# A change to a kernel

A Trainium2 kernel in Tile. Each change is traced through the code before it is run; then its result is given, and at the end why.

## The inputs

From the reference program:

~~~python
D_MODEL = 1024
BATCH = 1
SEQ = 512
DEPTH = 1
DEC_BATCH = 1
DEC_SEQ = 512
PAST_LEN = 128
N_HEADS = 16
N_KV_HEADS = 4
HEAD_DIM = 64
Q_PER_KV = N_HEADS // N_KV_HEADS
WINDOW = 128
BLOCK = 128
N_BUCKETS = 32
MAX_DISTANCE = 128
ATTN_Q = N_HEADS * HEAD_DIM
ATTN_KV = N_KV_HEADS * HEAD_DIM
NEG_INF = -1e30
SSM_WIDTH = D_MODEL
SSM_GROUP = 16
SSM_GROUPS = SSM_WIDTH // SSM_GROUP
SSM_STATE = 64
N_DIR = 2
DT_MIN = 0.001
DT_MAX = 0.1
D_FF = 4 * D_MODEL
EPS = 1e-6
IN_SPLITS = (ATTN_Q, ATTN_Q + ATTN_KV, ATTN_Q + 2 * ATTN_KV,
             ATTN_Q + 2 * ATTN_KV + SSM_WIDTH,
             ATTN_Q + 2 * ATTN_KV + SSM_WIDTH + D_MODEL)
IN_COLS = ATTN_Q + 2 * ATTN_KV + SSM_WIDTH + 2 * D_MODEL
kernel_name = "hybrid_s5_window_gqa_encoder"
_drawn_inputs = setup_inputs
def setup_inputs(seed: int = 0) -> dict:
    key = jax.random.key(seed)
    ks = jax.random.split(key, 24)
    nrm = jax.random.normal
    f32 = jnp.float32
    G, P, C = SSM_GROUPS, SSM_STATE, SSM_GROUP
    lam_im_base = jnp.broadcast_to(jnp.pi * jnp.arange(P, dtype=f32), (DEPTH, N_DIR, G, P))
    return {
        "x_prompt": nrm(ks[0], (BATCH, SEQ, D_MODEL), f32),
        "x_sample": nrm(ks[1], (DEC_BATCH, DEC_SEQ, D_MODEL), f32),
        "rel_table": 0.2 * nrm(ks[2], (N_BUCKETS, N_HEADS), f32),
        "ln1": 1.0 + 0.02 * nrm(ks[3], (DEPTH, D_MODEL), f32),
        "w_in": nrm(ks[4], (DEPTH, D_MODEL, IN_COLS), f32) * D_MODEL ** -0.5,
        "q_gain": 1.0 + 0.02 * nrm(ks[5], (DEPTH, HEAD_DIM), f32),
        "k_gain": 1.0 + 0.02 * nrm(ks[6], (DEPTH, HEAD_DIM), f32),
        "sink": 0.5 * nrm(ks[7], (DEPTH, N_HEADS), f32),
        "lam_re": -0.5 + 0.01 * nrm(ks[8], (DEPTH, N_DIR, G, P), f32),
        "lam_im": lam_im_base + 0.01 * nrm(ks[9], (DEPTH, N_DIR, G, P), f32),
        "log_dt": jax.random.uniform(ks[10], (DEPTH, N_DIR, G), f32,
                                     math.log(DT_MIN), math.log(DT_MAX)),
        "b_re": nrm(ks[11], (DEPTH, N_DIR, G, P, C), f32) * (2.0 * C) ** -0.5,
        "b_im": nrm(ks[12], (DEPTH, N_DIR, G, P, C), f32) * (2.0 * C) ** -0.5,
        "c_re": nrm(ks[13], (DEPTH, N_DIR, G, C, P), f32) * (2.0 * P) ** -0.5,
        "c_im": nrm(ks[14], (DEPTH, N_DIR, G, C, P), f32) * (2.0 * P) ** -0.5,
        "d_skip": nrm(ks[15], (DEPTH, SSM_WIDTH), f32),
        "w_glu": nrm(ks[16], (DEPTH, D_MODEL, D_MODEL), f32) * D_MODEL ** -0.5,
        "b_glu": 0.01 * nrm(ks[17], (DEPTH, D_MODEL), f32),
        "w_out": nrm(ks[18], (DEPTH, D_MODEL, D_MODEL), f32) * D_MODEL ** -0.5,
        "ln2": 1.0 + 0.02 * nrm(ks[19], (DEPTH, D_MODEL), f32),
        "w_up": nrm(ks[20], (DEPTH, D_MODEL, D_FF), f32) * D_MODEL ** -0.5,
        "w_down": nrm(ks[21], (DEPTH, D_FF, D_MODEL), f32) * D_FF ** -0.5,
    }
def setup_inputs(seed=0):
    import zlib
    import numpy as np
    out = dict(_drawn_inputs(seed))
    spreads = {}
    factors = {'rel_table': 4.861,
     'ln1': 8.0,
     'q_gain': 8.0,
     'k_gain': 8.0,
     'sink': 8.0,
     'lam_re': 64.0,
     'lam_im': 19.862,
     'log_dt': 160.856,
     'b_re': 38.84,
     'b_im': 39.208,
     'c_re': 37.603,
     'c_im': 39.056,
     'b_glu': 64.0,
     'ln2': 8.66}
    for name, (base, spread) in spreads.items():
        noise = np.random.default_rng([zlib.crc32(name.encode()), seed]).standard_normal(out[name].shape)
        drawn = base * np.exp(spread * noise) if base else spread * noise
        out[name] = __import__('jax').numpy.asarray(drawn.astype(out[name].dtype))
    for name, factor in factors.items():
        out[name] = (out[name] * factor).astype(out[name].dtype)
    return out
~~~

## The kernel

This version passes the check below. Parts that the changes do not touch are left out, as marked.

~~~python
import itertools
import math
from contextlib import ExitStack
import numpy as np
import concourse.bass as bass
import concourse.tile as tile
from concourse import mybir
from concourse.masks import make_identity
from concourse._compat import with_exitstack
F32 = mybir.dt.float32
F32R = mybir.dt.float32r
I32 = mybir.dt.int32
# ... lines 13 to 15 left out
P = 128
D = 1024
SEQ = 512
NTOK = 1024
NT = NTOK // P
KT = D // P
NSEQ = 2
HALF = 512
CB = 256
N_HEADS = 16
N_KV = 4
G = 4
HD = 64
BLOCK = 128
NB = SEQ // BLOCK
# ... lines 31 to 34 left out
GROUPS = 64
STATE = 64
CH = 16
T = 8
NCHUNK = SEQ // T
SB = 8
SI = 4
SG = 4
SH = 2
# ... lines 44 to 55 left out
def hybrid_layer(ctx, tc, x, rel, onehot, ln1, w_qkv, w_ug, vectors, lam, coefs, w_glu, w_out, ln2,
                 w_up, w_down, out):
    nc = tc.nc
    V, S, PE, GP, SP = nc.vector, nc.scalar, nc.tensor, nc.gpsimd, nc.sync
    DRAM, PSUM = bass.MemoryType.DRAM, bass.MemoryType.PSUM
    const = ctx.enter_context(tc.tile_pool(name="const", bufs=1))
    small = ctx.enter_context(tc.tile_pool(name="small", bufs=4))
    dram = ctx.enter_context(tc.tile_pool(name="dram", bufs=1, space=DRAM))
    front = ExitStack()
    ps_acc = front.enter_context(tc.tile_pool(name="ps_acc", bufs=3, space=PSUM))
    ps_s = front.enter_context(tc.tile_pool(name="ps_s", bufs=2, space=PSUM))
    ps_t = front.enter_context(tc.tile_pool(name="ps_t", bufs=2, space=PSUM))
    ps_o = front.enter_context(tc.tile_pool(name="ps_o", bufs=1, space=PSUM))
    opers = ExitStack()
    def acc():
        return ps_acc.tile([P, 512], F32, tag="acc", name="acc")
    def tps():
        return ps_t.tile([P, 512], F32, tag="tps", name="tps")
# ... lines 74 to 81 stand in the diff
    ga_scr = dram.tile([KT, P, NTOK], F32, name="ga_scr")
    gs_scr = dram.tile([KT, P, NTOK], F32, name="gs_scr")
    mix_scr = dram.tile([KT, P, NTOK], F32, name="mix_scr")
    x1_scr = dram.tile([NTOK, D], F32, name="x1_scr")
    a_scr = dram.tile([7, P, NPAIR, HALF], F32, name="a_scr")
    rs_scr = dram.tile([NSEQ, N_HEADS, HALF], F32, name="rs_scr")
    line_one = dram.tile([N_HEADS, LINE], F32, name="line_one")
    line_scr = dram.tile([N_HEADS, P, LINE], F32, name="line_scr")
    ident = const.tile([P, P], F32, name="ident")
    make_identity(nc, ident)
    neg_half = const.tile([P, 16], F32, name="neg_half")
# ... lines 93 to 95 left out
    bglu_sb, gain_q, gain_k, nsink = [vec[:, a:b] for a, b in ((0, 8), (8, 9), (9, 10), (10, 26))]
    dd = vec[:, 26:58].rearrange("p (x g) -> p x g", g=2)
    def load_column(src, sub):
        hi = cpool.tile([P, KT, P], F32R, tag="c_hi", name="c_hi")
        lo = cpool.tile([P, KT, P], F32R, tag="c_lo", name="c_lo")
        for i in range(2):
            sl = slice(i * KT // 2, (i + 1) * KT // 2)
            raw = cpool.tile([P, KT // 2, P], F32, tag="c_raw", name="c_raw")
            SP.dma_start(raw, src[:, sl, :])
            S.copy(hi[:, sl, :], raw)
            sub(lo[:, sl, :], raw, hi[:, sl, :].bitcast(F32))
        return hi, lo
    def normed_rows(xt, gain_bc, pool):
        junk = pool.tile([P, D], F32, tag="rn_x", name="rn_junk")
        ss = small.tile([P, 1], F32, tag="ss", name="ss")
        S.activation(junk, xt, AF.Square, scale=D ** -0.5, accum_out=ss)
        rs = small.tile([P, 1], F32, tag="rs", name="rs")
        GP.tensor_scalar_add(ss, ss, EPS)
        GP.tensor_tensor(rs, ss, neg_half[:, 0:1], op=ALU.pow)
        xn = pool.tile([P, D], F32, tag="rn_xn", name="rn_xn")
        V.scalar_tensor_tensor(xn, xt, rs, gain_bc, op0=ALU.mult, op1=ALU.mult)
        return xn
    def turn_rows(xn, kq, dst_hi, dst_lo, col):
        ps = tps()
        for i in range(4):
            kk = kq * 4 + i
            PE.transpose(ps[:, i * P:(i + 1) * P], xn[:, kk * P:(kk + 1) * P], ident)
        psv = ps.rearrange("p (k t) -> p k t", k=4)
        h = dst_hi[:, kq * 4:kq * 4 + 4, col:col + P]
        S.copy(h, psv)
        V.tensor_sub(dst_lo[:, kq * 4:kq * 4 + 4, col:col + P], psv, h.bitcast(F32))
    def mm3(ps, a, b, first, last):
# ... lines 128 to 144 stand in the diff
    cpool = cpool_cm.__enter__()
    evp_cm = tc.tile_pool(name="evp", bufs=2)
    evp = evp_cm.__enter__()
    er = cf.tile([P, 9, GROUPS], F32, name="er")
    ei = cf.tile([P, 9, GROUPS], F32, name="ei")
    br_p = cf.tile([P, GROUPS, T], F32, name="br_p")
    bi_p = cf.tile([P, GROUPS, T], F32, name="bi_p")
    fr = cf.tile([P, GROUPS], F32, name="fr")
    fi = cf.tile([P, GROUPS], F32, name="fi")
    es = cf.tile([P, 9, GROUPS], F32, name="es")
    bs_p = cf.tile([P, GROUPS, T], F32, name="bs_p")
    dmask = vec_pad[:, 64:64 + CH]
    lbt = cf.tile([P, 2, SB, 64], F32, name="lbt")
    columns = [("u", U_BLK + c) for c in range(KT)] + [("a", GA_BLK + c) for c in range(KT)] + [("s", GS_BLK + c) for c in range(KT)]
    loaded, key_tiles, sigmoids = [], [], set()
    phase = {"next": 0, "raw": [], "units": 2 * 3 * KT * NSEQ * len(columns) + 3 * KT * NT, "gelu": False}
    def fetch():
# ... lines 162 to 165 left out
        if i < len(columns):
            shape, src = [P, KT // 2, P], w_ug[columns[i][1]]
# ... lines 168 to 170 left out
        phase["raw"] = [cpool.tile(shape, F32, tag="c_raw", name="c_raw") for _ in range(2)]
        for b, raw in enumerate(phase["raw"]):
            SP.dma_start(raw, src[:, b * shape[1]:(b + 1) * shape[1], :])
    def split(b):
        if not phase["raw"]:
            return
        raw = phase["raw"].pop(0)
        k, n = raw.shape[1:]
        if b == 0:
            loaded.append([cpool.tile([P, 2 * k, n], F32R, tag=tag, name=tag) for tag in ("c_hi", "c_lo")])
        hi, lo = [q[:, b * k:(b + 1) * k, :] for q in loaded[-1]]
# ... lines 182 to 185 left out
    def products(w, s, finish, splits=False):
        ps = acc()
        for n in range(3 * KT):
            k, p = divmod(n, 3)
            wi, hi = [(0, 0), (0, 1), (1, 0)][p]
# ... lines 191 to 198 left out
        dst = evp.tile([P, NTOK], F32, tag="ev", name="up" if kind == "u" else "sg")
# ... lines 200 to 214 left out
    def key_products():
        for t in range(NT):
            if t % 4 == 0:
                key_tiles.append(evp.tile([P, 4, N_KV, HD], F32, tag="ev", name="keys"))
            kt = key_tiles[-1][:, t % 4]
            ps = acc()[:, 0:CB]
            for n in range(3 * KT):
                k, p = divmod(n, 3)
                hi, lo = loaded[len(columns) + k // 4]
# ... lines 224 to 239 left out
    def fillers():
        (one, store_one), (two, store_two) = column(0), column(1)
        yield from one[0]
        for _ in range(8):
# ... lines 244 to 249 left out
        for i in range(2, len(columns)):
            parts, store = column(i)
# ... lines 252 to 264 left out
    order.enter_context(tc.manual_schedule(engines={mybir.EngineType.PE, mybir.EngineType.Pool}))
    with tc.tile_pool(name="xin", bufs=2, reuse_waits="tile") as xin, tc.tile_pool(name="ssmc", bufs=1) as sc:
# ... lines 267 to 299 left out
        ps = ps_o.tile([P, 512], F32, tag="po", name="line")
# ... lines 301 to 331 left out
        S.activation(sh, ang, AF.Sin, scale=0.5)
# ... lines 333 to 341 left out
        for n in (1, 2, 4):
            a, b = slice(1, n + 1), slice(n + 1, 2 * n + 1)
            tr, ti = [t[:, n:n + 1, :].to_broadcast([P, n, GROUPS]) for t in (pr, pi)]
            t1, t2 = tm1[:, 0:n], tm2[:, 0:n]
# ... lines 346 to 374 left out
    with tc.tile_pool(name="hst", bufs=1) as hp:
# ... lines 376 to 384 left out
        with tc.tile_pool(name="ssmt", bufs=2) as sp:
            def tables(c):
# ... lines 387 to 405 left out
                for q in range(SB // SG):
                    g0 = c * SB + q * SG
# ... lines 408 to 470 left out
                V.tensor_mul(dg, dv[:, :, None].to_broadcast([P, SB // 2, CH]),
                             dmask[:, None, :].to_broadcast([P, SB // 2, CH]))
                V.tensor_add(ks[:, :, 8, :], ks[:, :, 8, :], dg)
                lv = lag_scr[:, gs].rearrange("c (q e g) l n -> e c q g l n", e=2, g=SH)
                for e in range(2):
                    kv = ks[e * 64:(e + 1) * 64].rearrange("p (q g) n c -> p q g n c", g=SH)
                    for q in range(SB // SG):
                        GP.dma_start(lv[e, :, q, :, 8:15, :], kv[0:16, q, :, 0:7, :])
                        GP.dma_start(lv[e, :, q, :, 0:7, :], kv[16:32, q, :, 1:8, :])
                        GP.dma_start(lv[e, :, q, :, 7, :], kv[32:48, q, :, 8, :])
            pull(144)
            for c in range(KT):
                tables(c)
        coef_cm.__exit__(None, None, None)
        for t in range(T):
            GP.dma_start(toep_scr[:, t], lag_scr[:, :, 7 - t:15 - t, :].rearrange("c g l n -> c g (l n)"))
        with tc.tile_pool(name="ssmo", bufs=2) as sp:
            def load_batch(g0):
                u_sb = sp.tile([P, SB, NSEQ * NCHUNK], F32, tag="u_sb", name="u_sb")
                GP.dma_start(u_sb, u_scr[g0:g0 + SB].rearrange("g c t k -> (c t) g k"))
                toep = sp.tile([P, SB, T, CH], F32, tag="toep", name="toep")
                GP.dma_start(toep.rearrange("p g t c -> p g (t c)"),
                             toep_scr[:, :, g0:g0 + SB].rearrange("c t g n -> (c t) g n"))
                return u_sb, toep
            def load_table(g0):
                ctab = sp.tile([P, SI, 2, 9 * CH], F32, tag="ctab", name="ctab_in", bufs=3)
                GP.dma_start(ctab.rearrange("p g r n -> p (g r n)"),
                             ct_scr[:, g0:g0 + SI].rearrange("p g r n -> p (g r n)"))
                return ctab
            ahead = [load_batch(0)]
            ahead_c = [load_table(0), load_table(SI), load_table(2 * SI)]
            ahead.append(load_batch(SB))
# ... lines 503 to 510 stand in the diff
                V.tensor_add(h[:, i + 1], t1, t2)
                pull(15)
            phase["gelu"] = True
            pull(32)
            def state_rows(q):
                st = sp.tile([P, 2, SH, NSEQ, NCHUNK], F32, tag="st", name="st", bufs=3)
                hv = h[:, :, :, q * SH:(q + 1) * SH, :].rearrange("p k r g s -> p r (g s) k")
                sv = st.rearrange("p r g s k -> p r (g s) k")
                V.tensor_copy(sv[64:128], hv[64:128, :, :, ::-1])
                if q % 2 == 0:
                    S.copy(sv[0:64], hv[0:64])
# ... lines 522 to 535 stand in the diff
                    o = ps[:, g * P:(g + 1) * P]
                    PE.matmul(o, toep[:, g0 % SB + g].rearrange("p t c -> p (t c)"), u_sb[:, g0 % SB + g, :],
                              start=True, stop=False)
                    for ri in range(2):
                        PE.matmul(o, ctab[:, g0 % SI + g, ri, 0:T * CH],
# ... lines 541 to 557 stand in the diff
        ap.tile([P, 40], F32, name="apart", bufs=1)
        kn = ac.tile([P, NT, N_KV, HD], F32, name="kn")
        va = ac.tile([P, NT, N_KV, P], F32R, name="va")
        def rows_block(w, t, fn):
            ps = acc()
            for k in range(KT):
                hi, lo = w[k // 4]
                mm3(ps[:, 0:CB], [q[:, k, (t % 4) * P:(t % 4 + 1) * P] for q in hT[t // 4]],
                    [hi[:, k % 4, :], lo[:, k % 4, :]], k == 0, k == KT - 1)
            fn(t, ps[:, 0:CB])
        def v_evac(t, ps):
            psv = ps.rearrange("p (h d) -> p h d", h=N_KV)
            S.copy(va[:, t, :, 0:HD], psv)
            V.tensor_sub(va[:, t, :, HD:P], psv, va[:, t, :, 0:HD].bitcast(F32))
        steps = [(j, sq) for j in range(N_KV) for sq in range(NSEQ)]
        weights, keys, queries, biases = {}, {}, {}, {}
        def weight_pieces(j):
            weights[j] = []
            pool = ap if j % 2 == 0 else cpool
            def piece(i):
                if i % 2 == 0:
                    weights[j].append((pool.tile([P, KT // 2, CB], F32R, tag="c_hi", name="w_hi"),
                                       pool.tile([P, KT // 2, CB], F32R, tag="c_lo", name="w_lo")))
                hi, lo = weights[j][-1]
                sl = slice(i % 2 * 2, i % 2 * 2 + 2)
                raw = cpool.tile([P, 2, CB], F32, tag="c_raw", name="w_raw")
                SP.dma_start(raw, w_qkv[Q_BLK + j][:, i * 2:i * 2 + 2, :])
                S.copy(hi[:, sl, :], raw)
                return lambda: V.tensor_sub(lo[:, sl, :], raw, hi[:, sl, :].bitcast(F32))
            return [lambda i=i: piece(i) for i in range(4)]
        def load_biases(j):
            biases[j] = []
            for h in range(G):
                bias = ap.tile([P, 3 * BLOCK], F32, tag="bias", name="bias", bufs=5)
                SP.dma_start(bias, bass.AP(line_scr.tensor, line_scr.offset + (j * G + h) * P * LINE + BLOCK - 1,
                                           [[LINE - 1, P], [1, 3 * BLOCK]]))
                biases[j].append(bias)
        def key_copies(j, sq):
            kd = ap.tile([P, 4, 2, HD], F32, tag="qn", name="kd")
            GP.tensor_copy(kd, kn[:, sq * 4:sq * 4 + 4, j, None, :].to_broadcast([P, 4, 2, HD]))
            return kd
        def key_turn(j, sq, kd):
            kh = ap.tile([P, HALF], F32R, tag="kh", name="kh")
            kl = ap.tile([P, HALF], F32R, tag="kl", name="kl")
            keys[j, sq] = (kh, kl)
            ps = tps()
            for t in range(4):
                PE.transpose(ps[:, t * P:(t + 1) * P], kd[:, t].rearrange("p a d -> p (a d)"), ident)
            S.activation(kh, ps, AF.Copy, scale=gain_k)
            V.scalar_tensor_tensor(kl, ps, gain_k, kh.bitcast(F32), op0=ALU.mult, op1=ALU.subtract)
# ... lines 608 to 614 stand in the diff
                for i in range(self.k, min(self.k + n, 3 * KT)):
                    k, p = divmod(i, 3)
                    hi, lo = weights[j][k // 4]
                    act, w = [(0, hi), (0, lo), (1, hi)][p]
                    PE.matmul(self.ps, hT[sq][act][:, k, col:col + P], w[:, k % 4, :], start=i == 0, stop=i == 3 * KT - 1)
                self.k += n
            def square(self):
                self.psv = self.ps.rearrange("p (h d) -> p h d", h=G)
                self.sq = ap.tile([P, G, HD], F32, tag="sq", name="sq", bufs=1)
                S.activation(self.sq, self.psv, AF.Square, scale=HD ** -0.5)
            def power(self):
                ms = small.tile([P, G], F32, tag="ms", name="ms")
                V.reduce_sum(ms, self.sq, axis=AX.X)
                self.rq = small.tile([P, G], F32, tag="rq", name="rq")
                GP.tensor_scalar_add(ms, ms, EPS)
                GP.tensor_tensor(self.rq, ms, neg_half[:, 0:G], op=ALU.pow)
            def norm(self):
# ... lines 632 to 638 stand in the diff
                self.ptv = self.pt[0:64].rearrange("p (h t) -> p h t", h=G)
                self.dst = queries[self.key][:, :, self.t * P:(self.t + 1) * P]
                S.activation(self.dst[0:64], self.ptv, AF.Copy, scale=gain_q[0:64])
            def low(self):
                V.scalar_tensor_tensor(self.dst[64:128], self.ptv, gain_q[0:64], self.dst[0:64].bitcast(F32),
                                       op0=ALU.mult, op1=ALU.subtract)
        class Unit:
            def __init__(self, j, sq, qb, sums, ya):
                self.j, self.sq, self.qb, self.sums, self.ya = j, sq, qb, sums, ya
                self.k0, self.k1 = max(qb - 1, 0), min(qb + 2, NB)
                self.nkb, self.nk = self.k1 - self.k0, (self.k1 - self.k0) * P
                self.tails = []
                self.p = ap.tile([P, G, 1 + 3 * BLOCK], F32, tag="p", name="p", bufs=3)
                GP.tensor_copy(self.p[:, :, 0], nsink[:, j * G:(j + 1) * G])
                self.nmx = small.tile([P, G], F32, tag="nmx", name="nmx")
                self.s, self.pt, self.hl = {}, {}, {}
            def scores(self, h):
                ps = self.s[h] = sps()
                qs = queries[self.j, self.sq][:, h, self.qb * P:(self.qb + 1) * P]
                for i, kk in enumerate(keys[self.j, self.sq]):
                    PE.matmul(ps[:, 0:self.nk], qs, kk[:, self.k0 * P:self.k1 * P], start=i == 0, stop=i == 1)
            def largest(self, h):
                hh, b0 = self.j * G + h, (self.k0 - self.qb + 1) * P
                V.tensor_tensor_reduce(self.p[:, h, 1:1 + self.nk], self.s[h][:, 0:self.nk],
                                       biases[self.j][h][:, b0:b0 + self.nk], -1.0,
                                       nsink[:, hh:hh + 1], ALU.add, ALU.min, self.nmx[:, h:h + 1])
            def exp(self, h):
                p = self.p[:, h, 0:1 + self.nk]
                S.activation(p, p, AF.Exp, bias=self.nmx[:, h:h + 1], scale=-1.0,
                             accum_out=self.sums[:, h, self.qb:self.qb + 1])
            def turn(self, i):
                pt = self.pt[i] = tps()
                for h in range(G):
                    PE.transpose(pt[:, h * P:(h + 1) * P], self.p[:, h, 1 + i * P:1 + (i + 1) * P], ident)
            def high(self, i):
                ph = ap.tile([P, 512], F32R, tag="ph", name="ph")
                S.copy(ph, self.pt[i])
                self.hl[i] = [ph]
            def low(self, i):
                pl = ap.tile([P, 512], F32R, tag="pl", name="pl")
                V.tensor_sub(pl, self.pt[i], self.hl[i][0].bitcast(F32))
                self.hl[i].append(pl)
            def value(self, i, part):
                if i == 0 and part == 0:
                    self.po = ps_o.tile([P, 512], F32, tag="po", name="po")
                vv = va[:, self.sq * 4 + self.k0 + i, self.j, :]
                PE.matmul(self.po, vv, self.hl[i][part], start=i + part == 0, stop=i == self.nkb - 1 and part == 1)
            def lower_part(self):
                self.ol = ap.tile([64, G, P], F32, tag="ol", name="ol", bufs=1)
                S.copy(self.ol, self.po[64:128].rearrange("p (h t) -> p h t", h=G))
            def add(self):
                pov = self.po[0:64].rearrange("p (m e t) -> p m e t", m=2, e=2)
                olv = self.ol.rearrange("p (m e) t -> p m e t", m=2)
                for e in range(2):
                    V.tensor_add(self.ya[e * 64:(e + 1) * 64, :, self.qb * P:(self.qb + 1) * P], pov[:, :, e], olv[:, :, e])
        class Divide:
            def __init__(self, j, sq, sums, ya, last=False):
                self.j, self.sq, self.sums, self.ya, self.last = j, sq, sums, ya, last
                self.queue = GP if last else SP
            def invert(self):
                self.rs = small.tile([P, G * NB], F32, tag="rsum", name="rsum", bufs=2)
                V.reciprocal(self.rs, self.sums.rearrange("p h b -> p (h b)"))
            def turn(self):
                j, sq = self.j, self.sq
                pt = tps()
                PE.transpose(pt[0:G * NB, 0:P], self.rs, ident)
                row = ap.tile([G * NB, P], F32, tag="row", name="row", bufs=1)
                S.copy(row, pt[0:G * NB, 0:P])
                self.queue.dma_start(rs_scr[sq, j * G:(j + 1) * G, :].rearrange("h (b t) -> (h b) t", b=NB), row)
                self.fac = (ap.tile([P, 2, HALF], F32, tag="ya", name="fac") if self.last
                            else evp.tile([P, 2, HALF], F32, tag="ev", name="fac"))
                for e in range(2):
                    src = rs_scr[sq, j * G + e, :]
                    self.queue.dma_start(self.fac[e * 64:(e + 1) * 64],
                                         bass.AP(rs_scr.tensor, src.offset, [[0, 64], [2 * HALF, 2], [1, HALF]]))
            def multiply(self):
                j, sq = self.j, self.sq
# ... lines 716 to 721 stand in the diff
                hi, lo = [pool.tile([P, KT // 2, CB], F32R, tag=t, name=n) for t, n in (("c_hi", "w_hi"), ("c_lo", "w_lo"))]
                raw = ap.tile([P, KT // 2, CB], F32, tag=tag, name="w_in", bufs=bufs)
                SP.dma_start(raw, src[:, e * 4:e * 4 + 4, :])
                for sl in (slice(0, 2), slice(2, 4)):
                    S.copy(hi[:, sl, :], raw[:, sl, :])
                    V.tensor_sub(lo[:, sl, :], raw[:, sl, :], hi[:, sl, :].bitcast(F32))
                halves.append((hi, lo))
            return halves
        for sq in range(NSEQ):
            SP.dma_start(kn[:, sq * 4:sq * 4 + 4], key_tiles[sq])
        w_q = whole_block(w_qkv[Q_BLK], ap, "ya", 2)
        weights[0] = w_q
        w_v = whole_block(w_qkv[V_BLK], cpool, "p", 3)
        load_biases(0)
        kd = key_copies(0, 0)
        rows = None
        for t in range(4):
            new = Tile(0, 0, t)
            new.project(3 * KT)
            new.square()
            new.power()
            new.norm()
            if rows:
                rows.turn()
                rows.high()
                rows.low()
            rows = new
            rows_block(w_v, t, v_evac)
            if t == 0:
# ... lines 751 to 766 stand in the diff
                nxt = steps[i + 1] if i + 1 < len(steps) else None
                sums = small.tile([P, G, NB], F32, tag="sm", name="sm", bufs=2)
# ... lines 769 to 783 stand in the diff
                    cur.largest(0)
                    if qb == 3 and late:
                        late.multiply()
                    cur.scores(1)
                    if owed:
                        owed.add()
                    cur.largest(1)
                    if n3:
                        prev.turn(0)
                        prev.high(0)
                    project(6)
                    if n3:
                        prev.low(0)
                    cur.exp(0)
                    cur.exp(1)
                    if rows and not rows.qn:
                        rows.norm()
                    if qb == 0 and nxt:
                        kd = key_copies(*nxt)
                    if div:
                        div.invert()
                    cur.scores(2)
                    cur.largest(2)
                    if n3:
                        prev.turn(1)
                        prev.high(1)
                    project(4)
                    if n3:
                        prev.value(0, 0)
                    project(2)
                    cur.exp(2)
                    cur.scores(3)
                    if lower:
                        lower()
                        lower = None
# ... lines 819 to 824 left out
                    if n3 > 2:
                        prev.turn(2)
                    if kd:
                        key_turn(*nxt, kd)
                    if div:
                        div.turn()
                    project(4)
                    if rows:
                        rows.high()
                        rows.low()
                    if n3 > 2:
                        prev.high(2)
                    if n3:
                        prev.value(1, 0)
                    cur.exp(3)
                    if n3 > 2:
                        prev.low(2)
                    project(4)
                    if n3:
                        prev.value(1, 1)
                    project(4)
                    if n3 > 2:
                        prev.value(2, 0)
                        prev.value(2, 1)
                    if new:
                        new.square()
                    if n3:
                        prev.lower_part()
                    if extra:
                        lower = extra.pop(0)()
                    if qb == 1:
                        late = div
                    owed, prev, rows = prev, cur, new
# ... lines 858 to 890 stand in the diff
    wpool_cm = tc.tile_pool(name="wpool", bufs=1, side="right", reuse_waits="tile")
    wpool = wpool_cm.__enter__()
    def row_piece(w, half, k, raw):
        SP.dma_start(raw, w_out[half, :, k])
        S.copy(w[0][:, k], raw)
        V.tensor_sub(w[1][:, k], raw, w[0][:, k].bitcast(F32))
    w_rows = [slot(wpool), None]
# ... lines 898 to 904 stand in the diff
                for t_, scr in zip(ab_, (mix_scr, ga_scr, gs_scr)):
                    GP.dma_start(t_, scr[m, :, s * HALF:(s + 1) * HALF])
                at, ga, gs_ = ab_
                for gate, blk in ((ga, GA_BLK), (gs_, GS_BLK)):
# ... lines 909 to 920 stand in the diff
                V.tensor_sub(mt[1][:, m, :], gl, mt[0][:, m, :].bitcast(F32))
            row_piece(w_rows[0], 0, m, cpool.tile([P, HALF], F32, tag="c_raw", name="w_raw"))
    cpool_cm.__exit__(None, None, None)
    t4p_cm = tc.tile_pool(name="t4p", bufs=1, reuse_waits="tile")
    t4p = t4p_cm.__enter__()
    w_rows[1] = slot(slot_a)
    b0, b1, t23 = mixT[0], mixT[1], slot(slot_b)
    t4 = [t4p.tile([P, 4, HALF], F32R, name=f"t4_{i}") for i in range(2)]
    B11, B21 = [[q[:, k:k + 4, :] for q in b0] for k in (0, 4)]
    T1, B22 = [[q[:, k:k + 4, :] for q in b1] for k in (0, 4)]
    T2, T3 = [[q[:, k:k + 4, :] for q in t23] for k in (0, 4)]
    T4 = [q[:, 0:4, :] for q in t4]
    fpre_cm = tc.tile_pool(name="fpre", bufs=2, reuse_waits="tile")
    fpre = fpre_cm.__enter__()
    first = []
    with tc.tile_pool(name="rn2", bufs=2, reuse_waits="tile") as rn2:
        ln2_bc = rn2.tile([P, D], F32, name="ln2_bc", bufs=1)
        SP.dma_start(ln2_bc, ln2.to_broadcast([P, D]))
        for k in range(KT):
            row_piece(w_rows[1], 1, k, rn2.tile([P, HALF], F32, tag="w_raw", name="w_raw", bufs=3))
        def rows_of(sq, t):
            return slice((sq * 4 + t) * P, (sq * 4 + t + 1) * P)
        def out_half(x1, sq, t, b):
            ps = acc()
            for k in range(KT):
                mm3(ps, [q[:, k, t * P:(t + 1) * P] for q in mixT[sq]], [q[:, k, :] for q in w_rows[b]],
                    k == 0, k == KT - 1)
            xs = x1[:, b * HALF:(b + 1) * HALF]
            V.tensor_add(xs, ps, xs)
        for t in range(NT // 2):
# ... lines 951 to 958 left out
            if t == 0:
                for i in range(2):
                    raw = rn2.tile([P, 4, P], F32, tag="w_raw", name="f_raw", bufs=3)
                    SP.dma_start(raw, w_up[0, :, i])
                    hi = fpre.tile([P, 4, P], F32R, tag="f_hi", name="f_hi")
                    lo = fpre.tile([P, 4, P], F32R, tag="f_lo", name="f_lo")
# ... lines 965 to 1007 left out
    ps_m = ctx.enter_context(tc.tile_pool(name="ps_m", bufs=8, space=PSUM, reuse_waits="tile"))
    def bank():
        return ps_m.tile([P, HALF], F32, tag="bank", name="bank")
    with tc.tile_pool(name="up", bufs=2, reuse_waits="tile") as fp:
        turn = itertools.count()
        def parts(src):
            i = next(turn) % KT
            hi, lo = [q[:, i, :].rearrange("p (k n) -> p k n", k=4) for q in ring]
# ... lines 1016 to 1044 left out
        for r in range(NPAIR):
            raw = fp.tile([P, 4, 4, P], F32, tag="u_raw", name="u_raw")
# ... lines 1047 to 1067 left out
            t1 = combine(V.tensor_add, a21, a22, "t1")
            put_a(5, t1)
            t2 = combine(V.tensor_sub, t1, a11, "t2")
# ... lines 1071 to 1078 left out
    with tc.tile_pool(name="downb", bufs=1, side="right", reuse_waits="tile") as db, \
            tc.tile_pool(name="down", bufs=2, side="right", reuse_waits="tile") as dp, \
            tc.tile_pool(name="down0", bufs=2, side="right", reuse_waits="tile") as d0, \
            tc.tile_pool(name="downc", bufs=1, reuse_waits="tile") as dc:
# ... lines 1083 to 1087 left out
        def product_d(n):
            ps = [bank() for _ in range(4)]
            for r in range(0, NPAIR, 2):
# ... lines 1091 to 1093 left out
                new = {1: (k1, 0, 0), 5: (k2, 0, 1), 6: (k3, 1, 1), 2: (k3, 1, 0)}.get(n)
# ... lines 1095 to 1101 left out
                for src, tag in ((a, "a"), (b, "b")):
                    hi = (d0 if tag == "a" else dp).tile([P, 2, HALF], F32R, tag=tag + "_hi", name=tag + "_hi")
                    lo = dp.tile([P, 2, HALF], F32R, tag=tag + "_lo", name=tag + "_lo")
# ... lines 1105 to 1119 left out
        ps = product_d(1)
# ... lines 1121 to 1125 left out
        ps = product_d(5)
# ... lines 1127 to 1131 left out
        ps = product_d(6)
# ... lines 1133 to 1135 left out
        ps = product_d(3)
# ... lines 1137 to 1140 left out
        ps = product_d(7)
# ... lines 1142 to 1146 left out
        ps = product_d(2)
# ... lines 1148 to 1150 left out
        ps = product_d(4)
# ... lines 1152 to 1207 left out
def kernel(**inputs):
# ... lines 1209 to 1212 left out
    for name, a in layout(inputs).items():
        arrays[f"in_{name}_dram"] = a
        args.append(nc.dram_tensor(f"in_{name}_dram", a.shape, mybir.dt.from_np(a.dtype), kind="ExternalInput").ap())
# ... lines 1216 to 1221 left out
~~~

## The check

Each version is built for the chip and then run in the instruction-level simulator with its race detector on. The run must end, and the outputs must be finite and agree with the reference within bounds. A version can fail by a data race, a semaphore race, a deadlock, NaN or inf, wrong values, a read of memory that it has not written, or a refusal by the build. The simulator fills memory that was never written with NaN and refuses most reads of bytes that still belong to an earlier tile. Tile gives a tile its slot at its first write; tiles of one tag take their slots in the order in which the code first writes them, while other ready work may be reordered; a deadlock over slots is found when the kernel is built. The race detector takes semaphore waits and drains, with what follows from them, as order. Queue order serves between TensorE's matmuls and transposes, except in the row-tile case below; on another engine it does not order a compute instruction's write after an earlier compute instruction's read, whatever the distance. It also counts as data races, when nothing orders them, two engines on one PSUM bank and 32-partition quadrant, reads included; two matmuls from different row tiles of one tiling mode into one bank and quadrant; and two Pool instructions in which different Q7 cores both read or both write the same 16 partitions, the cores being counted from each operand's start partition. A wait on an engine's compute instruction covers its earlier compute instructions. Most reads of SBUF or PSUM bytes last written under another tensor's name are refused, padding included.

## Change 1, to the kernel above

~~~diff
--- before.py
+++ after.py
@@ -74,8 +74,8 @@
     def sps():
         return ps_s.tile([P, 512], F32, tag="sps", name="sps")
     u_scr = dram.tile([GROUPS, CH, T, NSEQ * NCHUNK], F32, name="u_scr")
-    y_scr = dram.tile([T, CH, GROUPS, NSEQ * NCHUNK], F32, name="y_scr")
-    y2_scr = dram.tile([GROUPS, CH, T, NSEQ * NCHUNK], F32, name="y2_scr")
+    y_scr = dram.tile([2, T, CH, GROUPS, NSEQ * NCHUNK], F32, name="y_scr")
+    y2_scr = dram.tile([2, GROUPS, CH, T, NSEQ * NCHUNK], F32, name="y2_scr")
     ct_scr = dram.tile([P, GROUPS, 2, 9 * CH], F32, name="ct_scr")
     toep_scr = dram.tile([CH, T, GROUPS, T * CH], F32, name="toep_scr")
     lag_scr = dram.tile([CH, GROUPS, 15, CH], F32, name="lag_scr")
@@ -128,17 +128,16 @@
         PE.matmul(ps, a[0], b[0], start=first, stop=False)
         PE.matmul(ps, a[0], b[1], start=False, stop=False)
         PE.matmul(ps, a[1], b[0], start=False, stop=last)
-    def proj_T(w, m, act):
-        ps = acc()
-        for k in range(KT):
-            ws = [t[:, k, m * P:(m + 1) * P] for t in w]
-            mm3(ps, ws, [t[:, k, :] for t in act], k == 0, k == KT - 1)
-        return ps
+    def glu_step(ps, w, k, s):
+        rows = [q[:, k % 4].rearrange("p (t s k) -> p t s k", t=T, s=NSEQ)[:, :, s, :] for q in yT[k // 4]]
+        for p, (wi, yi) in enumerate(((0, 0), (0, 1), (1, 0))):
+            PE.matmul(ps, w[wi][:, k, :], rows[yi], start=k + p == 0, stop=k == KT - 1 and p == 2)
+            yield
     def slot(pool):
         return [pool.tile([P, KT, HALF], F32R, tag=f"act{i}", name=f"act{i}") for i in range(2)]
-    hpool_cm = tc.tile_pool(name="hpool", bufs=1, side="right")
-    hpool = hpool_cm.__enter__()
-    hT = [[hpool.tile([P, KT, HALF], F32R, name=f"hT{s}_{i}") for i in range(2)] for s in range(NSEQ)]
+    slot_a = opers.enter_context(tc.tile_pool(name="slot_a", bufs=1, side="right", reuse_waits="tile"))
+    slot_b = opers.enter_context(tc.tile_pool(name="slot_b", bufs=1, side="right", reuse_waits="tile"))
+    hT = [slot(slot_b), slot(slot_a)]
     coef_cm = tc.tile_pool(name="coef", bufs=1, side="right")
     cf = coef_cm.__enter__()
     cpool_cm = tc.tile_pool(name="cpool", bufs=2)
@@ -503,8 +502,7 @@
             order.close()
             order.enter_context(tc.manual_schedule(engines={mybir.EngineType.PE, mybir.EngineType.Activation, mybir.EngineType.DVE}))
             for i in range(1, NCHUNK - 1):
-                t1 = sp.tile([P, 2, GROUPS, NSEQ], F32, tag="t1", name="t1", bufs=1)
-                t2 = sp.tile([P, 2, GROUPS, NSEQ], F32, tag="t2", name="t2", bufs=1)
+                t1, t2 = [sp.tile([P, 2, GROUPS, NSEQ], F32, tag="st", name=n, bufs=3) for n in ("t1", "t2")]
                 V.tensor_mul(t1, h[:, i], a8r)
                 V.tensor_mul(t2, h[:, i, ::-1], a8i)
                 V.tensor_add(t1, t1, h[:, i + 1])
@@ -522,14 +520,22 @@
                 else:
                     V.tensor_copy(sv[0:64], hv[0:64])
                 return st
+            def rounded(y, parts, g):
+                S.copy(parts[0][:, g:g + SH, :], y)
+                return lambda: V.tensor_sub(parts[1][:, g:g + SH, :], y, parts[0][:, g:g + SH, :].bitcast(F32))
+            def store_y(parts, ga):
+                for e in range(2):
+                    S.dma_start(y_scr[e, :, :, ga:ga + SI].rearrange("t c g k -> (t c) (g k)"),
+                                parts[e].rearrange("p g k -> p (g k)").bitcast(F32))
             states = [state_rows(0), state_rows(1)]
+            remainder = full = None
             for q in range(GROUPS // SH):
                 g0 = q * SH
                 if g0 % SB == 0:
                     u_sb, toep = ahead.pop(0)
-                    ysb = sp.tile([P, SB, NSEQ * NCHUNK], F32, tag="ysb", name="ysb")
                 if g0 % SI == 0:
                     ctab = ahead_c.pop(0)
+                    ysp = [sp.tile([P, SI, NSEQ * NCHUNK], F32R, tag=f"y{n}", name=f"y{n}") for n in ("hi", "lo")]
                 st = states.pop(0)
                 ps = sps()
                 for g in range(SH):
@@ -541,17 +547,23 @@
                                   st[:, ri, g].rearrange("p s k -> p (s k)"), start=False, stop=ri == 1)
                 if q + 2 < GROUPS // SH:
                     states.append(state_rows(q + 2))
-                S.activation(ysb[:, g0 % SB:g0 % SB + SH, :].rearrange("p g k -> p (g k)"), ps[:, 0:SH * P],
-                             AF.Gelu_apprx_tanh)
+                if remainder:
+                    remainder()
+                if full:
+                    store_y(*full)
+                    full = None
+                yg = sp.tile([P, SH, NSEQ * NCHUNK], F32, tag="yg", name="yg")
+                S.activation(yg.rearrange("p g k -> p (g k)"), ps[:, 0:SH * P], AF.Gelu_apprx_tanh)
+                remainder = rounded(yg, ysp, g0 % SI)
+                if (g0 + SH) % SI == 0:
+                    full = ysp, g0 + SH - SI
                 pull(-(-(phase["units"] - 84) // (GROUPS // SH - q)))
                 if (g0 + SH) % SI == 0 and g0 + SH + 2 * SI < GROUPS:
                     ahead_c.append(load_table(g0 + SH + 2 * SI))
                 if (g0 + SH) % SB == 0 and g0 + SH + SB < GROUPS:
                     ahead.append(load_batch(g0 + SH + SB))
-                if (g0 + SH) % SB == 0:
-                    ga = g0 + SH - SB
-                    S.dma_start(y_scr[:, :, ga:ga + SB].rearrange("t c g k -> (t c) (g k)"),
-                                ysb.rearrange("p g k -> p (g k)"))
+            remainder()
+            store_y(*full)
             pull(phase["units"])
             order.close()
     with tc.tile_pool(name="att", bufs=2, reuse_waits="tile") as ap, tc.tile_pool(name="attc", bufs=1, reuse_waits="tile") as ac:
@@ -608,7 +620,7 @@
             queries[j, sq] = ap.tile([P, G, HALF], F32R, tag="qa", name="qa")
         class Tile:
             def __init__(self, j, sq, t):
-                self.key, self.t, self.k, self.qn = (j, sq), t, 0, None
+                self.key, self.t, self.k, self.qn, self.pt = (j, sq), t, 0, None, None
                 self.ps = acc()[:, 0:CB]
             def project(self, n):
                 (j, sq), col = self.key, self.t * P
@@ -632,7 +644,7 @@
                 self.qn = ap.tile([P, G, HD], F32, tag="qn", name="qn")
                 V.tensor_mul(self.qn, self.psv, self.rq[:, :, None].to_broadcast([P, G, HD]))
             def turn(self):
-                self.pt = acc()
+                self.pt = self.pt or acc()
                 for h in range(G):
                     PE.transpose(self.pt[0:64, h * P:(h + 1) * P], self.qn[:, h], ident)
             def high(self):
@@ -716,6 +728,35 @@
                 V.tensor_mul(self.ya, self.ya, self.fac)
                 self.queue.dma_start(mix_scr[2 * j:2 * j + 2, :, sq * HALF:(sq + 1) * HALF].rearrange("m p t -> p m t"),
                                      self.ya)
+        glu_w, glu_ps = {}, {}
+        def glu_pieces(m, pool):
+            def piece(i):
+                if i == 0:
+                    glu_w[m] = [pool.tile([P, KT, P], F32R, tag=tag, name="g" + tag) for tag in ("c_hi", "c_lo")]
+                hi, lo = [q[:, i * KT // 2:(i + 1) * KT // 2, :] for q in glu_w[m]]
+                raw = cpool.tile([P, KT // 2, P], F32, tag="c_raw", name="c_raw")
+                SP.dma_start(raw, w_glu[m][:, i * KT // 2:(i + 1) * KT // 2, :])
+                S.copy(hi, raw)
+                return lambda: V.tensor_sub(lo, raw, hi.bitcast(F32))
+            return [lambda i=i: piece(i) for i in range(2)]
+        def load_y(m):
+            if m % 4 == 0:
+                yT.append([q.rearrange("p (m s) k -> p m (s k)", s=2) for q in slot((slot_b, slot_a)[m // 4])])
+            for e in range(2):
+                SP.dma_start(yT[-1][e][:, m % 4, :].bitcast(F32), y2_scr[e, m * 8:(m + 1) * 8].rearrange("g c t k -> (g c) (t k)"))
+        def glu_products(group):
+            for key in group:
+                glu_ps[key] = acc()
+            for k in range(KT):
+                for m, s in group:
+                    yield from glu_step(glu_ps[m, s], glu_w[m], k, s)
+        def early_products():
+            yield from glu_products([(0, 0), (0, 1)])
+            yield from glu_products([(1, 0)])
+        early = early_products()
+        def glu_pull(n):
+            for _ in itertools.islice(early, n):
+                pass
         def whole_block(src, pool, tag, bufs):
             halves = []
             for e in range(2):
@@ -751,16 +792,18 @@
                 key_turn(0, 0, kd)
         for t in range(4, NT):
             rows_block(w_v, t, v_evac)
-        def nop(*_):
-            pass
         def pieces_of(i):
             if i == 0:
                 return weight_pieces(1)
+            if i == 5 or i == 6:
+                return glu_pieces(i - 5, ap)
+            if i == 7:
+                return glu_pieces(2, cpool) + glu_pieces(3, cpool)
             if i % 2 == 1:
                 pending[:] = weight_pieces(i // 2 + 2) if i // 2 + 2 < N_KV else []
                 return pending[:2]
             return pending[2:]
-        pending = []
+        pending, yT = [], []
         prev = owed = lower = None
         with tc.manual_schedule(engines={mybir.EngineType.PE, mybir.EngineType.Activation, mybir.EngineType.DVE}):
             for i, (j, sq) in enumerate(steps):
@@ -769,15 +812,19 @@
                 ya = ap.tile([P, 2, HALF], F32, tag="ya", name="ya")
                 extra = pieces_of(i)
                 for qb in range(NB):
-                    if 1 <= i < 3:
-                        t = (i - 1) * NB + qb
-                        SP.dma_start(y2_scr[:, :, t, :].rearrange("g c k -> c g k"), y_scr[t])
+                    if 1 <= i < 5:
+                        e, t = divmod((i - 1) * NB + qb, T)
+                        GP.dma_start(y2_scr[e, :, :, t, :].rearrange("g c k -> c g k"), y_scr[e, t])
+                    for m in {6: (qb,), 7: ((4, 5), (6,), (7,), ())[qb]}.get(i, ()):
+                        load_y(m)
                     cur = Unit(j, sq, qb, sums, ya)
                     n3 = prev.nkb if prev else 0
                     div = Divide(*steps[i - 1], *done) if qb == 1 and i > 0 else None
                     new = Tile(*nxt, qb) if nxt else None
-                    project = new.project if new else nop
+                    project = new.project if new else lambda n: glu_pull(n // 2)
                     kd = None
+                    if rows and not nxt:
+                        rows.pt = acc()
                     if rows and not rows.qn:
                         rows.power()
                     cur.scores(0)
@@ -858,33 +905,23 @@
                     if nxt and qb == NB - 1 and sq == 1:
                         load_biases(nxt[0])
                 done = sums, ya
-                if i == len(steps) - 2:
-                    hpool_cm.__exit__(None, None, None)
-                    slot_a = opers.enter_context(tc.tile_pool(name="slot_a", bufs=1, side="right", reuse_waits="tile"))
-                    slot_b = opers.enter_context(tc.tile_pool(name="slot_b", bufs=1, side="right", reuse_waits="tile"))
-                    yT = [slot(slot_b), slot(slot_a)]
-        owed.add()
-        for k in range(prev.nkb):
-            prev.turn(k)
-            prev.high(k)
-            prev.low(k)
-            prev.value(k, 0)
-            prev.value(k, 1)
-        prev.lower_part()
-        prev.add()
-        div = Divide(*steps[-1], *done, True)
-        div.invert()
-        div.turn()
-        div.multiply()
-        for m in range(KT):
-            yr = (ap if m % 2 else evp).tile([P, T, NSEQ, NCHUNK], F32, tag="c_lo" if m % 2 else "ev", name="yr")
-            SP.dma_start(yr.rearrange("p t s k -> p (t s k)"),
-                         y2_scr[m * 8:(m + 1) * 8].rearrange("g c t k -> (g c) (t k)"))
-            for sy in range(NSEQ):
-                yv = yr[:, :, sy, :].rearrange("p t k -> p k t")
-                hi = yT[sy][0][:, m, :].rearrange("p (k t) -> p k t", t=T)
-                S.copy(hi, yv)
-                V.tensor_sub(yT[sy][1][:, m, :].rearrange("p (k t) -> p k t", t=T), yv, hi.bitcast(F32))
+            owed.add()
+            glu_pull(6)
+            for k in range(prev.nkb):
+                prev.turn(k)
+                prev.high(k)
+                prev.low(k)
+                glu_pull(4)
+            for k in range(prev.nkb):
+                prev.value(k, 0)
+                prev.value(k, 1)
+            prev.lower_part()
+            prev.add()
+            div = Divide(*steps[-1], *done, True)
+            div.invert()
+            glu_pull(24)
+            div.turn()
+            div.multiply()
     evp_cm.__exit__(None, None, None)
     slot_c = opers.enter_context(tc.tile_pool(name="slot_c", bufs=1, side="right", reuse_waits="tile"))
     slot_d = opers.enter_context(tc.tile_pool(name="slot_d", bufs=1, side="right", reuse_waits="tile"))
@@ -898,7 +935,7 @@
     mixT = [slot(slot_c), slot(slot_d)]
     with tc.tile_pool(name="glu", bufs=3, reuse_waits="tile") as gpool:
         for m in range(KT):
-            w = load_column(w_glu[m], V.tensor_sub)
+            w = glu_w[m] if m in glu_w else load_column(w_glu[m], V.tensor_sub)
             for s in range(NSEQ):
                 mt = mixT[s]
                 ab_ = [gpool.tile([P, HALF], F32, tag=f"mx{i}", name=f"mx{i}") for i in range(3)]
@@ -909,12 +946,18 @@
                     if (blk + m, s) not in sigmoids:
                         S.activation(gate, gate, AF.Sigmoid)
                 yy = gpool.tile([P, HALF], F32, tag="yy", name="yy", bufs=1)
-                V.tensor_add(yy, yT[s][0][:, m, :].bitcast(F32), yT[s][1][:, m, :].bitcast(F32))
+                parts = [q[:, m % 4].bitcast(F32).rearrange("p (t s k) -> p t s k", t=T, s=NSEQ)[:, :, s, :] for q in yT[m // 4]]
+                V.tensor_add(yy.rearrange("p (k t) -> p t k", t=T), *parts)
                 V.tensor_mul(gs_, gs_, yy)
                 V.tensor_mul(at, at, ga)
-                ps = proj_T(w, 0, yT[s])
+                ps = glu_ps.get((m, s))
+                if ps is None:
+                    ps = acc()
+                    for k in range(KT):
+                        for _ in glu_step(ps, w, k, s):
+                            pass
                 gl = gpool.tile([P, HALF], F32, tag="gl", name="gl", bufs=2)
-                S.activation(gl, ps, AF.Sigmoid, bias=bglu_sb[:, m:m + 1])
+                S.activation(gl.rearrange("p (k t) -> p k t", t=T), ps.rearrange("p (t k) -> p k t", t=T), AF.Sigmoid, bias=bglu_sb[:, m:m + 1])
                 V.tensor_mul(gl, gl, gs_)
                 V.tensor_add(gl, gl, at)
                 S.copy(mt[0][:, m, :], gl)
~~~

### Trace

1. Hunks, in order.
   - `y_scr` and `y2_scr` gain a leading 2 (high and low parts).
   - `proj_T` gives way to the generator `glu_step`. `hpool` gives way to `slot_a`/`slot_b`, tags act0 and act1, `bufs=1`.
   - `t1`/`t2` move to tag "st" (3 slots).
   - The output loop gets `yg`, tags "yhi"/"ylo", `rounded` and `store_y`.
   - `Tile.pt` may be set in advance.
   - `glu_pieces`, `load_y`, `glu_products` and `glu_pull` are new.
   - `pieces_of` fills i=5..7. y2 copies move to the Pool queue for i=1..4, and `load_y` runs at i=6 and 7.
   - The tail is interleaved with GLU matmuls, and the old `yr` code goes.
   - The GLU loop uses `glu_w`, `glu_ps` and (t k) column order.

2. Do `t1`/`t2` fit tag "st"? `st` has 2·2·2·64 = 512 floats per partition and `t1` has 2·64·2 = 256, so the slot is large enough. Trip i=1 takes slots 0 and 1, and the next takes slots 2 and 0. Each is written whole before it is read. For the states, two slots are filled, and `state_rows(2)` takes the third. It closes with `bufs=3`.

3. Output loop. At q=0, g0=0: `yg` is written, `rounded` copies to hi[:, 0:2], and the subtraction is kept. At q=1 the kept call writes lo[:, 0:2], then hi[:, 2:4], and `full = ysp, 0`. At q=2 a new `ysp` exists but is unwritten; `remainder()` writes the old lo[:, 2:4], then `store_y` sends both. At q=31 the calls after the loop finish ga=60. Both parts are complete at each store, 4·128 = 512 columns against (g k) = 512. `yg` alternates over two slots and its kept reader is issued before the second reuse. Nothing is lost.

4. DRAM turn. `divmod((i - 1) * NB + qb, T)` gives (0,0) at i=1, qb=0, (1,0) at i=3, qb=0, and (1,7) at i=4, qb=3. All 16 slices precede `load_y(0)` at i=6. `y_scr[e, t]` is c g k, as is the rearranged destination. Both ends are Tile tiles, so the completion waits are generated.

5. Does `load_y` overwrite a live `hT`? `hT[0]` is in `slot_b`. Its last projections are for (3,0), made at i=5; `load_y(0)` comes at i=6. `hT[1]` in `slot_a` is last read at i=6, qb=3, and `load_y(4)` comes at i=7, qb=0. The view is [128, 4, 1024], and the source for one m is 8·16 partitions by 8·128 columns. Fully filled by m=0..7.

6. PSUM "acc", 3 slots, at i=7, qb=0. `rows.ps` holds one. `project(6)` pulls 3 steps and first-writes (0,0) in step 1; (0,1) is first written in step 4. `rows.norm()` frees `rows.ps`, so `rows.pt` can take its slot. (1,0) is first written after 48 steps. Printed projects give 24 per block, halved to 12, hence 48 by the end of qb=3; then 6 + 2·4 + 24 = 38 covers the remaining 24. Lines 819 to 824 are left out; a project there would only advance this. k=4 starts at step 25, in qb=2, with m=4..7 loaded or issued by then. `rows.pt` is freed by `rows.low()`. No cycle arises here, and after the attention all three slots hold (0,0), (0,1), (1,0).

7. Column order. `glu_step` streams [128, 8, 64] in (t, k) order. The sigmoid reads `ps` through "p (t k) -> p k t" and writes `gl` through "p (k t) -> p k t". `yy` is written in the same (k t) order, through "p (k t) -> p t k". `start=k + p == 0` is true once per bank. A three-dimensional moving operand against a two-dimensional output has equal counts, 512.

8. Weights. Tag c_hi in `ap` has two slots of 4 KiB: `weights[0]` fills 0 and 1, `weights[2]` again, then `glu_w[0]` slot 0 at i=5 and `glu_w[1]` slot 1 at i=6. `weights[2]` is last read at i=4. `glu_w[2]` and `glu_w[3]` go to `cpool` at i=7, after the last read of `weights[3]` at i=6. `cpool` stays open to the end of the GLU loop.

9. Who reads `glu_w[0]` and `glu_w[1]`? `early_products` covers (0,0), (0,1) and (1,0) only. In the GLU loop `w = glu_w[m] if m in glu_w`, and at m=1, s=1 `glu_ps.get((1, 1))` is None. So 24 matmuls read `glu_w[1]`, a tile of `ap`. But `with tc.tile_pool(name="att", ...) as ap` closed before `evp_cm.__exit__`. No printed line copies or reloads it.

10. What takes those bytes? Left stack: `evp` 2·4 = 8 KiB at base B, then `ap`. Both are gone and `gpool` starts at B: mx0, mx1, mx2 of 6 KiB each (B to B+18), yy 2, gl 4, ending at B+24. In `ap`, first come `apart` (160 bytes), then, by `whole_block`, c_hi 8 KiB and c_lo 8 KiB, so about B+8.2 to B+24.2. If tags lie in first-use order, `glu_w[1]` lies under mx1/mx2 and, for its low part, under `gl`. By size alone little room remains elsewhere, since four act slots and `wpool` take 160 KiB on the right.

11. What order follows? A release depends on all accessors of its tile, which includes the (1,1) matmuls. With `reuse_waits="tile"`, `gl` for (0,0) waits for `glu_w[1]` to be released. The (1,1) matmuls need an acc slot. All three are held until `S.activation(gl..., ps...)` reads (0,0), and that activation needs `gl`. So matmul (1,1) waits for the activation, the activation waits for `gl`'s bytes, and those wait for matmul (1,1). That is a cycle. If instead closing the pool released the tile regardless, m=0 and (1,0) gate tiles would overwrite the weights and the read would meet another tile's data. The Trainium skill does not say which.

12. Remaining: `glu_w[2]`/`[3]` release before `load_column` for m=4 and 5, in code order. `self.pt or acc()` depends on a tile being truthy; nothing printed says otherwise.

13. Weighing. The one fault is the read of `glu_w[1]` at (1,1) after its pool closed, certain on every schedule. With releases depending on every accessor, slot allocation should find the cycle at build. A stale read or an outright refusal is the alternative. The forecast is a deadlock.

Verdict before the run: it deadlocks (chance of passing: 6 in 100).

### Result

The version deadlocked.

~~~text
DeadlockException: Deadlock detected!
Tile w_raw_8400 (needed by I-8401, InstDMACopy from kernel.py::931) is waiting for a slot of tag 'c_raw' of pool 'cpool' (bufs=2); all of that tag's slots are held by w_raw_8253, w_raw_8314.
Tile acc_8283 (needed by I-8284, InstMatmult from kernel.py::134) is waiting for a slot of tag 'acc' (without tag= or offset=, a tile's tag is its name) of pool 'ps_acc' (bufs=3); all of that tag's slots are held by acc_7838, acc_7839, acc_8135.
If the tiles on a line above must be live at the same time, raise bufs= for their tag or give some of them another tag.
  line 1260, in kernel: with tile.TileContext(nc) as tc:
~~~

## Trying a fix

Steps 9 and 11 hold: acc_8283 is (1,1), blocked by acc_7838, acc_7839, acc_8135; w_raw_8400 queues behind it. The patch moves `glu_w[1]`'s last read before `ap`'s close, so (1,1) takes an idle `sps` bank. Also, the last `lower` (`glu_w[3]`'s low half) was never called.

~~~diff
--- before.py
+++ after.py
@@ -747,5 +747,5 @@
         def glu_products(group):
             for key in group:
-                glu_ps[key] = acc()
+                glu_ps[key] = sps() if key == (1, 1) else acc()
             for k in range(KT):
                 for m, s in group:
@@ -753,5 +753,5 @@
         def early_products():
             yield from glu_products([(0, 0), (0, 1)])
-            yield from glu_products([(1, 0)])
+            yield from glu_products([(1, 0), (1, 1)])
         early = early_products()
         def glu_pull(n):
@@ -907,4 +907,5 @@
                 done = sums, ya
             owed.add()
+            lower()
             glu_pull(6)
             for k in range(prev.nkb):
@@ -920,5 +921,5 @@
             div = Divide(*steps[-1], *done, True)
             div.invert()
-            glu_pull(24)
+            glu_pull(48)
             div.turn()
             div.multiply()
~~~

Early products now number 96. The printed projects pull 48, and the tail pulls up to 6 + 8 + 48, so all finish inside `ap`. Both `sps` slots are free once the last scores are read, and the GLU loop finds (1,1) in `glu_ps`. The added `lower()` writes the half that m=3 reads. The risks are left-out lines between the attention and the GLU loop, and value or race faults that the build failure hid. Chance of passing: 77 in 100.

The patched version passed the check.

The run confirms that the patched version builds and passes; it was not run on a chip. The patch cures the fault: the last read of `glu_w[1]` now comes before `ap` closes. It takes back no line's purpose, but an `sps` bank stays held until m=1. Making `glu_w[1]` in `cpool` at i=7, after the last read of `weights[3]`, with a last `lower()` still called and `glu_w[3]` left to `load_column`, may be another mend. The added `lower()` was not tested alone. The count of pulls and the free `sps` slots rest partly on left-out lines.

## Why change 1 failed

The deciding rule is that a tile's release depends on all its accessors, even when its pool has closed. The message names the three `acc` banks that (1,1) waits for. That their evacuation waits in turn for the bytes of `glu_w[1]`, and that `w_raw_8400` waits because of the same cycle, is inferred from this rule, and the patch bears it out. Before the change each GLU weight came from `load_column` in `cpool`, open through the loop, and no `acc` bank's evacuation waited for a later product. The second fault's rule is that a kept closure writes nothing until it is called; before the change i=7 got no pieces.

On a chip. The build stops while the instructions are being ordered, so no program exists and nothing reaches a chip.

The trace in hindsight. The forecast was right. Steps 9 and 11 decided it. Step 13's "The one fault" is false: there are two. At i=7 `pieces_of` gives four pieces, and the closure kept at qb=3 is never called in the failing version, so k 4 to 7 of `glu_w[3]`'s low part stay unwritten, yet m=3 would read them. Step 8 covered those tiles without checking their writers. The failure from this was not run; the patched version calls `lower()` for that half. Step 10's placement was a guess, and the result confirms no address. By its own figures the high part of `glu_w[1]`, in the second slot, would lie at about B+12.2 to B+16.2, under mx2 alone and not under mx1. The doubt in step 11 about release at pool closing is settled in favour of waiting.

To carry over. When work is moved ahead of a pool's close, check for every tile made in that pool whether some product still reads it afterwards and which limited slots that product needs. When a deferred half-step is kept for the next trip, check who calls the last one.
